# A change to a kernel

A Trainium2 kernel in Tile. Each change is traced through the code before it is run; then its result is given, and at the end why.

## The inputs

From the reference program:

~~~python
D_MODEL = 1024
BATCH = 1
SEQ = 1024
DEPTH = 1
HEAD_DIM = 64
ATTN_HEADS_PER_GROUP = 8
DILATED_GROUPS = ((128, 1), (512, 4), (2048, 16))
N_GROUPS = 3
ATTN_WIDTH = ATTN_HEADS_PER_GROUP * HEAD_DIM
N_ATTN_HEADS = N_GROUPS * ATTN_HEADS_PER_GROUP
QBLOCK = 128
N_BUCKETS = 32
MAX_DISTANCE = 2048
RWKV_HEADS = 8
RWKV_HEAD_SIZE = 64
RWKV_WIDTH = RWKV_HEADS * RWKV_HEAD_SIZE
DECAY_LORA = 64
AAA_LORA = 64
GN_EPS = 64e-5
RMS_EPS = 1e-6
QKV_COLS = 3 * N_GROUPS * ATTN_WIDTH
OFF_ATTN_GATE = QKV_COLS
OFF_RWKV = OFF_ATTN_GATE + ATTN_WIDTH
RWKV_SHIFT_COLS = 3 * RWKV_WIDTH + DECAY_LORA + AAA_LORA
OFF_RWKV_GATE = OFF_RWKV + RWKV_SHIFT_COLS
OFF_MERGE = OFF_RWKV_GATE + RWKV_WIDTH
IN_COLS = OFF_MERGE + 2 * D_MODEL
DEPTH_2 = 2
N_A_LAYERS = DEPTH_2 // 2
N_B_LAYERS = DEPTH_2 - N_A_LAYERS
CHUNK = 128
A_WIDTH = 2 * D_MODEL
A_GROUPS = 8
A_GROUP_CH = A_WIDTH // A_GROUPS
N_Q_HEADS = D_MODEL // HEAD_DIM
N_KV_HEADS = 4
Q_PER_KV = N_Q_HEADS // N_KV_HEADS
def setup_inputs(seed=0):
    out = dict(first_inputs(seed))
    for name, value in second_inputs(seed + 1).items():
        if name != "x":
            out[name + "_2"] = value
    return out
def setup_inputs(seed=0):
    import zlib
    import numpy as np
    out = dict(_drawn_inputs(seed))
    spreads = {}
    factors = {'rwkv_ln_b': 5.25, 'a_ln_g_2': 2.926, 'a_ln_b_2': 6.997}
    for name, (base, spread) in spreads.items():
        noise = np.random.default_rng([zlib.crc32(name.encode()), seed]).standard_normal(out[name].shape)
        drawn = base * np.exp(spread * noise) if base else spread * noise
        out[name] = __import__('jax').numpy.asarray(drawn.astype(out[name].dtype))
    for name, factor in factors.items():
        out[name] = (out[name] * factor).astype(out[name].dtype)
    return out
~~~

## The kernel

This version passes the check below. Parts that the changes do not touch are left out, as marked.

~~~python
import math
from contextlib import ExitStack
import numpy as np
import concourse.bass as bass
import concourse.tile as tile
from concourse import mybir
F32 = mybir.dt.float32
F32R = mybir.dt.float32r
I32 = mybir.dt.int32
AF = mybir.ActivationFunctionType
ALU = mybir.AluOpType
AX = mybir.AxisListType
PSUM = bass.MemoryType.PSUM
DRAM = bass.MemoryType.DRAM
T = 1024
D = 1024
NEG = -1.0e30
DECAY = 0.5 * math.exp(-0.5)
DILATIONS = (1, 4, 16)
STEPS = 128
NG_LATE = 5
C_ID, C_TRI, C_MASK, C_ONES, C_I2, C_HS, C_CAU, C_IB = 0, 128, 256, 384, 512, 576, 640, 768
C_END = 1024
def t5_bucket(dist):
    d = np.maximum(np.asarray(dist), 0)
    ratio = np.log(np.maximum(d, 1).astype(np.float32) / 16) / np.float32(math.log(2048 / 16))
    large = 16 + (ratio * 16).astype(np.int32)
    large = np.minimum(large, 31)
    return np.where(d < 16, d, large).astype(np.int32)
# ... lines 30 to 62 left out
    def __init__(self, wait=2):
        self.gens = []
        self.wait = wait
        self.left = 0
    def add(self, g):
        self.gens.append(g)
    def tick(self):
        if self.left > 0:
            self.left -= 1
            return
        w = self.step()
        self.left = (w or self.wait) - 1
    def step(self):
        while self.gens:
            try:
                return next(self.gens[0]) or self.wait
            except StopIteration:
                self.gens.pop(0)
        return 0
class Bag:
    def __init__(self):
        self.gens = []
    def add(self, g):
        self.gens.append([0, g])
    def tick(self):
        for e in list(self.gens):
            if e[0] > 0:
                e[0] -= 1
            else:
                self.advance(e)
    def advance(self, e):
        try:
            e[0] = (next(e[1]) or 2) - 1
        except StopIteration:
            self.gens.remove(e)
    def step(self):
        if self.gens:
            self.advance(self.gens[0])
        return 0
class Core:
    def __init__(self, tc, I, out):
        self.tc, self.nc, self.I, self.out = tc, tc.nc, I, out
        self.lanes = []
        self.jit = None
        self.ticks = 0
        self.late = []
        self.mms = 0
    def s2(self, name, dtype=F32, parts=128):
        t = self.S2.tile([parts, 512], dtype, tag="s2", name=name)
        return t
    def s4(self, name, dtype=F32, parts=128):
        t = self.S4.tile([parts, 1024], dtype, tag="s4", name=name)
        return t
    def bank(self, name="pb"):
        t = self.pb.tile([128, 512], F32, tag="b", name=name)
        return t
    def store(self, dst, src, n=4):
        self.late.append([n, dst, src])
    def flush(self):
        for _, dst, src in self.late:
            self.nc.sync.dma_start(dst, src)
        self.late = []
    def tick(self):
        self.ticks += 1
        for e in self.late:
            e[0] -= 1
        while self.late and self.late[0][0] <= 0:
            _, dst, src = self.late.pop(0)
            self.nc.sync.dma_start(dst, src)
        self.w_step()
        for ln in list(self.lanes):
            ln.tick()
        if self.jit is not None:
            self.jit()
    def drain(self, *lanes):
        while any(ln.gens for ln in lanes):
            for ln in lanes:
                ln.step()
    NRAW = 2
    def w_setup(self, pieces):
        self.pieces = pieces
        self.wr, self.wh = {}, {}
        self.w_dma, self.w_split, self.w_half = 0, 0, 0
        self.w_live = {}
        self.w_cap = {"f": 2, "t": 4, "k": 3, "k4": 4}
    def w_load(self):
        i = self.w_dma
        ap, kind, gain = self.pieces[i]
        t = self.s4("wraw")
        a, b = ap.shape[1], ap.shape[2]
        self.nc.sync.dma_start(t.rearrange("p (a b) -> p a b", a=a), ap)
        self.wr[i] = (t, a, b)
        self.w_dma += 1
# ... lines 156 to 159 left out
        _, kind, gain = self.pieces[i]
# ... lines 161 to 167 left out
        his, los, _, _ = self.wh[i]
# ... lines 169 to 178 left out
    def w_can_load(self):
        return self.w_dma < len(self.pieces) and self.w_dma - self.NRAW < self.w_split
    def w_can_split(self):
        if self.w_split >= self.w_dma:
            return False
        kind = self.pieces[self.w_split][1]
        return self.w_half > 0 or self.w_live.get(kind, 0) < self.w_cap[kind]
    def w_step(self):
        while self.w_can_load():
            self.w_load()
        if self.w_can_split():
            self.w_split_half()
    def w_get(self, i):
        while self.w_split <= i:
            while self.w_can_load():
                self.w_load()
            assert self.w_can_split(), (i, self.w_split, self.w_live)
            self.w_split_half()
        his, los, a, b = self.wh[i]
        m = a // 2
        def at(k):
            s = slice((k % m) * b, (k % m) * b + b)
            return his[k // m][:, s], los[k // m][:, s]
        return at
    def w_free(self, i):
        del self.wh[i]
        self.w_live[self.pieces[i][1]] -= 1
    def mm(self, ps, KT, op, after=None):
        nc = self.nc
        n, last = 0, 3 * KT - 1
        for k in range(KT):
            lh, ll, rh, rl = op(k)
            for a, b in ((lh, rh), (lh, rl), (ll, rh)):
                nc.tensor.matmul(ps, lhsT=a, rhs=b, start=(n == 0), stop=(n == last))
                n += 1
                if n % 4 == 0 and n <= last:
                    self.tick()
            if after is not None:
                after(k)
    def group(self, i, act, KT, half, evac, off=0):
        w = self.w_get(i)
        ps = self.pd.tile([128, 512], F32, tag="pd", name="pd")
        def op(k):
            wh, wl = w(k)
            ah, al = act(k, half)
            return wh[:, off:off + 128], wl[:, off:off + 128], ah, al
        self.mm(ps, KT, op)
        evac(ps, half)
        self.tick()
    def group_t(self, i0, act, KT, tt, evac, after=None, free=False):
        ps = self.pd.tile([128, 512], F32, tag="pd", name="pd")
        def op(k):
            wh, wl = self.w_get(i0 + k // 2)(k % 2)
            ah, al = act(k, tt)
            return ah, al, wh, wl
        def aft(k):
            if free and k % 2:
                self.w_free(i0 + k // 2)
            if after is not None:
                after(k)
# ... lines 239 to 241 left out
    def rsqrt(self, pool, x, out=None, n=3):
        nc = self.nc
        shp = list(x.shape)
        y = pool.tile(shp, F32, tag="nt_0", name="nt_0")
        nc.vector.tensor_scalar(out=y.bitcast(I32), in0=x.bitcast(I32), scalar1=-0.5, scalar2=1597463007.0,
                                op0=ALU.mult, op1=ALU.add)
        for i in range(n):
            a = pool.tile(shp, F32, tag="nt_a", name="nt_a")
            nc.vector.tensor_tensor(out=a, in0=y, in1=y, op=ALU.mult)
            b = pool.tile(shp, F32, tag="nt_b", name="nt_b")
            nc.vector.scalar_tensor_tensor(out=b, in0=a, scalar=-0.5, in1=x, op0=ALU.mult, op1=ALU.mult)
            y2 = out if out is not None and i == n - 1 else pool.tile(shp, F32, tag="nt_y", name="nt_y")
# ... lines 254 to 256 left out
    def rms(self, ss, out=None):
        ms = self.sm.tile(list(ss.shape), F32, tag="ms", name="ms")
        self.nc.vector.tensor_scalar(out=ms, in0=ss, scalar1=1.0 / D, scalar2=1e-6, op0=ALU.mult, op1=ALU.add)
        return self.rsqrt(self.sm, ms, out)
    def a8(self, name, dtype=F32R):
        t = self.A.tile([128, 4, 512], dtype, tag="a8", name=name)
        return t
    @staticmethod
    def act_views(hi, lo):
        def f(k, half):
            return hi[half, k // 4][:, k % 4, :], lo[half, k // 4][:, k % 4, :]
        def t(k, tt):
            s = slice((tt % 4) * 128, (tt % 4) * 128 + 128)
            return hi[tt // 4, k // 4][:, k % 4, s], lo[tt // 4, k // 4][:, k % 4, s]
        return f, t
# ... lines 272 to 286 left out
class Rwkv(Core):
    S4_LIM = 13
    def load_params(self):
        nc, I = self.nc, self.I
        def col(name, n):
            t = self.const.tile([128, n], F32, name="p_" + name)
            src = I[name]
            if name == "rwkv_r_k":
                src = src.rearrange("o h d -> o (h d)")
            nc.sync.dma_start(t, src.rearrange("o (c p) -> p (o c)", p=128))
            return t
        def fix(name, src, a, b):
            t = self.const.tile([128, src.shape[1]], F32, name=name)
            nc.gpsimd.tensor_scalar(out=t, in0=src, scalar1=a, scalar2=b, op0=ALU.mult, op1=ALU.add)
            return t
# ... lines 302 to 312 left out
    def rw_setup(self):
        nc, I = self.nc, self.I
# ... lines 315 to 321 left out
        for i in range(2):
# ... lines 323 to 325 left out
            ks = self.const.tile([128, 4, 2, 2], F32, name=f"KS{i}")
# ... lines 327 to 332 left out
        self.OR = self.dram.tile([4, 128, T], F32, name="OR")
# ... lines 334 to 338 left out
    def rw_lanes(self):
        return [self.lane_b, self.lane_i, self.lane_f]
    def rw_pump(self, cond):
        while not cond():
            for ln in self.rw_lanes():
                ln.step()
    def rw_add(self, p):
        self.lane_f.add(self.rw_front(p, 0))
        self.lane_f.add(self.rw_front(p, 1))
    def f4(self, name):
        while self.n4 + self.inv_need >= self.S4_LIM:
            yield 1
        self.n4 += 1
        t = self.s4(name)
        return t
    def shift_evac(self, dst, mcol, after=None):
        nc = self.nc
        carry = self.sm.tile([128, 1], F32, tag="carry", name="carry")
        def evac(ps, half):
            s = slice(512 * half, 512 * half + 512)
            m, om = self.mix[:, mcol:mcol + 1], self.omix[:, mcol:mcol + 1]
            A = self.s2("shA")
# ... lines 361 to 373 left out
    def rw_front(self, p, hf):
# ... lines 375 to 380 left out
        GAM, KS, TT = self.GAM, self.KS[par], self.TT[par]
        K = self.K
# ... lines 383 to 408 left out
        AR = ARt.rearrange("p (c a e t) -> p c a e t", a=2, e=2, t=64)
        BKt = yield from self.f4("BK")
        BK = BKt.rearrange("p (c x) -> p c x", x=256)
# ... lines 412 to 421 left out
        gC = self.sm.tile([128, 8], F32, tag="gC", name="gC", bufs=4)
# ... lines 423 to 441 left out
        for e in range(2):
            o = 0 if e else 64
            km = self.sm.tile([128, 4, 2], F32, tag="km", name="km")
            nc.vector.tensor_scalar(out=km[o:o + 64], in0=n2[o:o + 64, :, e, :], scalar1=1e-24, scalar2=None, op0=ALU.max)
            kr = self.sm.tile([128, 4, 2], F32, tag="kr", name="kr")
# ... lines 447 to 456 left out
        UV = UVt.rearrange("p (c e h d) -> p c e h d", c=4, e=2, h=2)
# ... lines 458 to 471 left out
        BS = BSt.rearrange("p (c e h d) -> p c e h d", c=4, e=2, h=2)
# ... lines 473 to 484 left out
        GA_ = GAt.rearrange("p (e c h t) -> p e c h t", e=2, c=4, h=2)
        GR_ = GRt.rearrange("p (e c h t) -> p e c h t", e=2, c=4, h=2)
# ... lines 487 to 524 left out
    def rw_inv(self, p, hf, d):
        nc = self.nc
        TT = self.TT[hf]
        GA_ = d["GA"]
        Gt = self.s2("Gd")
        Gd = Gt[:, 0:256].rearrange("p (n t) -> p n t", t=32)
        TN = Gt[:, 256:512].rearrange("p (n t) -> p n t", t=32)
# ... lines 532 to 540 left out
        X = Xt[:, 0:256].rearrange("p (a b) -> p a b", b=32)
# ... lines 542 to 544 left out
        U = Ut.rearrange("p (a b) -> p a b", b=32)
# ... lines 546 to 566 left out
    def rw_back(self, p, hf, d):
# ... lines 568 to 570 left out
        K = self.K
# ... lines 572 to 575 left out
        ps = pp()
# ... lines 577 to 584 left out
        Z = Zt[:, 0:256].rearrange("p (c h t) -> p c h t", c=4, h=2)
# ... lines 586 to 588 left out
        ps = pp()
# ... lines 590 to 619 left out
        NT = NTt.rearrange("p (c e t) -> p e c t", e=2, t=64)
# ... lines 621 to 640 left out
        S = self.S
        ps = pp()
        pS = ps.rearrange("p (c t) -> p c t", t=64)
        for c in range(8):
# ... lines 645 to 652 left out
            for h in range(2):
                hs = slice(64 * h, 64 * h + 64)
                nc.tensor.matmul(pS[hs, c, :], lhsT=BS[:, c // 2, c % 2, h, :], rhs=UV[:, c // 2, c % 2, h, :],
                                 start=True, stop=False)
            for h in range(2):
                hs = slice(64 * h, 64 * h + 64)
                nc.tensor.matmul(pS[hs, c, :], lhsT=NT[hs, c % 2, c // 2, :], rhs=S[hs, c, :], start=False, stop=True)
            nc.vector.tensor_scalar(out=nxt, in0=pS[:, c, :], scalar1=gC[:, c:c + 1], scalar2=None, op0=ALU.mult)
            yield 1
        yt = self.s2("yd")
        yd = yt.rearrange("p (c h d) -> p c h d", c=4, h=2)
        mu = self.sm.tile([128, 2, 4], F32, tag="gmu", name="gmu")
        for h in range(2):
            ps = pp()
            pY = ps[:, 0:256].rearrange("p (c d) -> p c d", d=64)
            hs = slice(64 * h, 64 * h + 64)
            for c in range(4):
                for e in range(2):
                    nc.tensor.matmul(pY[64 * e:64 * e + 64, c, :], lhsT=Rv[:, c, e, h, :], rhs=UV[:, c, e, h, :],
                                     start=True, stop=False)
                for e in range(2):
                    nc.tensor.matmul(pY[64 * e:64 * e + 64, c, :], lhsT=Rp[hs, e, c, :], rhs=S[hs, 2 * c + e, :],
                                     start=False, stop=True)
            sm = self.sm.tile([128, 4], F32, tag="gsum", name="gsum")
            nc.vector.tensor_reduce(out=sm, in_=pY, axis=AX.X, op=ALU.add)
# ... lines 678 to 685 left out
        vs = self.sm.tile([128, 4, 2], F32, tag="gvs", name="gvs")
        nc.vector.tensor_reduce(out=vs, in_=ysq, axis=AX.X, op=ALU.add)
        var = self.sm.tile([128, 4, 2], F32, tag="gvar", name="gvar")
# ... lines 689 to 692 left out
        ps = pp()
# ... lines 694 to 696 left out
        nc.scalar.activation(out=o1, in_=ps, func=AF.Identity, scale=self.ln_w[:, p:p + 1], bias=self.ln_b[:, p:p + 1])
        nc.gpsimd.tensor_tensor(out=o1, in0=o1, in1=bv, op=ALU.add)
        self.store(self.OR[p][:, 512 * hf:512 * hf + 512], o1, 6)
        yield
class Attn(Rwkv):
    def att_setup(self):
        self.pipe, self.to_norm, self.depth, self.pace = [], [], 1, (4, 4)
        self.att_O = {}
        self.SD = self.dram.tile([4, 3, 2, 2, T], F32, name="SD")
        self.WD = self.dram.tile([4, 3, 2, T], F32, name="WD")
        self.OA = self.dram.tile([4, 128, T], F32, name="OA")
        self.lane_a, self.lane_m = Lane(2), Lane(4)
    def att_bias(self):
        nc, I = self.nc, self.I
        hot = self.s4("hot")
        nc.sync.dma_start(hot[0:33, 0:768], I["const_hot"].rearrange("b g e -> b (g e)"))
        F = self.s4("Fb")
        tab = self.s2("tab")
        nc.gpsimd.memset(tab[32:33, 0:24], NEG)
        nc.sync.dma_start(tab[0:32, 0:24], I["rel_bias"])
        yield 6
        FD = self.FD = self.dram.tile([3, 8, 64, 256], F32, name="FD")
        for g in range(3):
            ps = self.bank()
            nc.tensor.matmul(ps[0:8, 0:256], lhsT=tab[0:33, 8 * g:8 * g + 8], rhs=hot[0:33, 256 * g:256 * g + 256],
                             start=True, stop=True)
            nc.vector.tensor_copy(out=F[0:8, 256 * g:256 * g + 256], in_=ps[0:8, 0:256])
            yield 1
# ... lines 725 to 727 left out
    def att_bias_load(self):
        nc, FD = self.nc, self.FD
        base = FD[0, 0, 0:1, :]
        self.BT = []
        for g in range(3):
            t = self.s4("BT")
            b = t[:, 0:768].rearrange("p (n k) -> p n k", n=4)
            for h in range(2):
                src = bass.AP(tensor=base.tensor, offset=base.offset + 16384 * (8 * g + h) + 63,
                              ap=[[255, 64], [32768, 4], [1, 192]])
                nc.sync.dma_start(b[64 * h:64 * h + 64], src)
            self.BT.append(b)
    @staticmethod
    def perm(t, dil):
        return t.rearrange("p (r l) -> p l r", r=dil)
    def att_evac(self, dst, dil, scale):
        nc = self.nc
        def evac(ps, half):
            n = 512 // dil
            if dil == 1:
                o, i = dst[:, 512 * half:512 * half + 512], ps
            else:
                o = self.perm(dst, dil)[:, n * half:n * half + n, :]
                i = ps.rearrange("p (l r) -> p l r", r=dil)
            if half == 0 or scale is not None:
                nc.scalar.activation(out=o, in_=i, func=AF.Copy, scale=1.0 if scale is None else scale)
            else:
                nc.vector.tensor_copy(out=o, in_=i)
        return evac
    def att_v(self, u):
        nc = self.nc
        Vt = self.s4("V")
        V = Vt.rearrange("p (i c) -> p i c", i=8)
        u["V"] = [(V, 0), (V, 64)]
        for q in range(2):
            ps = self.bank()
            for j in range(4):
                i = 4 * q + j
# ... lines 766 to 769 left out
            else:
                nc.scalar.copy(out=V[:, 4 * q:4 * q + 4, :], in_=pv)
            yield
    def att_Q(self, u, b):
        nc = self.nc
        q, k, L = u["q"], u["k"], u["L"]
        ps = self.bank()
        nks, cols = [], []
        for s in range(2):
            sb = 2 * b + s
            nk = 64 * (min((64 * sb % L) // 64, 2) + 1)
            end = 192 * (s + 1) if L > 64 or s == 0 else 256
            nks.append(nk)
            cols.append(slice(end - nk, end))
            for h in range(2):
                hs = slice(64 * h, 64 * h + 64)
                nc.tensor.matmul(ps[hs, cols[s]], lhsT=q[hs, 64 * sb:64 * sb + 64],
                                 rhs=k[hs, 64 * sb + 64 - nk:64 * sb + 64], start=True, stop=True)
        return dict(u=u, b=b, ps=ps, nk=nks, cols=cols)
    def att_S(self, it):
        nc = self.nc
        u, b, ps, nks, cols = it["u"], it["b"], it.pop("ps"), it["nk"], it["cols"]
        BT, ST = u["bias"], u["ST"]
        sb = slice(2 * b, 2 * b + 2)
        Sx = self.s2("Sx")
        Pt = it["P"] = self.s2("P")
        for s in range(2):
            nc.vector.tensor_tensor_reduce(out=Sx[:, cols[s]], in0=ps[:, cols[s]], in1=BT[:, 192 - nks[s]:192], scale=-1.0,
                                           scalar=3.0e38, op0=ALU.add, op1=ALU.min, accum_out=ST[:, 0, 2 * b + s:2 * b + s + 1])
        if "nsink" in u:
            nc.vector.tensor_scalar(out=ST[:, 0, sb], in0=ST[:, 0, sb], scalar1=u["nsink"], scalar2=None, op0=ALU.min)
        for s in range(2):
            nc.scalar.activation(out=Pt[:, cols[s]], in_=Sx[:, cols[s]], func=AF.Exp, scale=-1.0,
                                 bias=ST[:, 0, 2 * b + s:2 * b + s + 1], accum_out=ST[:, 1, 2 * b + s:2 * b + s + 1])
        self.att_norm()
        if "nsink" in u:
            es = self.sm.tile([128, 2], F32, tag="es", name="es", bufs=3)
            nc.scalar.activation(out=es, in_=ST[:, 0, sb], func=AF.Exp, bias=u["sink"])
            it["es"] = es
            self.to_norm.append(it)
    def att_norm(self):
        nc = self.nc
        while self.to_norm:
            it = self.to_norm.pop()
            es, b = it["es"], it["b"]
            nc.vector.tensor_tensor(out=es, in0=es, in1=it["u"]["ST"][:, 1, 2 * b:2 * b + 2], op=ALU.add)
            rd = self.sm.tile([128, 2], F32, tag="rd", name="rd", bufs=3)
            nc.vector.reciprocal(out=rd, in_=es)
            for s, c in enumerate(it["cols"]):
                nc.vector.tensor_scalar(out=it["P"][:, c], in0=it["P"][:, c], scalar1=rd[:, s:s + 1], scalar2=None, op0=ALU.mult)
    def att_B(self, it):
        nc = self.nc
        Pt, nk = it["P"], it["nk"]
        ps = self.bank()
        PT = self.s2("PT")
        it["PT"] = PT
        tr = lambda x, m=128: nc.tensor.transpose(ps[0:m, 128 * x:128 * x + 128], Pt[:, 128 * x:128 * x + m], self.ident)
        if nk == [64, 128]:
            tr(1, 64)
            tr(2)
            nc.scalar.copy(out=PT[0:64, 128:256], in_=ps[0:64, 128:256])
            nc.scalar.copy(out=PT[:, 256:384], in_=ps[:, 256:384])
        elif nk == [64, 64]:
            tr(1)
            nc.vector.tensor_copy(out=PT[:, 128:256], in_=ps[:, 128:256])
        else:
            tr(0)
            tr(1)
            tr(2)
            nc.scalar.copy(out=PT[:, 0:384], in_=ps[:, 0:384])
    def att_C(self, it):
        nc = self.nc
        u, b, PT, nk = it["u"], it["b"], it["PT"], it["nk"]
        if b == 0:
            u["O"] = [self.bank("psO"), self.bank("psO")]
        lo, hi, full = slice(0, 64), slice(64, 128), slice(0, 128)
        if nk == [64, 64]:
            plan = [[(1, lo, b)], [(1, hi, b)]]
        else:
            plan = [[(1, lo, b)], [(2, full, b)]]
            if nk[0] == 192:
                plan = [[(0, full, b - 1), (1, lo, b)], [(2, full, b), (1, hi, b - 1)]]
        for s in range(2):
            n = len(plan[s])
            for i, (blk, rows, vt) in enumerate(plan[s]):
                for h in range(2):
                    V, c = u["V"][h]
                    nc.tensor.matmul(u["O"][s][64 * h:64 * h + 64, 64 * b:64 * b + 64], lhsT=V[rows, vt, c:c + 64],
                                     rhs=PT[rows, 128 * blk + 64 * h:128 * blk + 64 * h + 64], start=(i == 0), stop=(i == n - 1))
        if b == 7:
            Og = self.s4("Og")
            Ov = Og.rearrange("p (b s q) -> p s b q", b=8, s=2)
            for s in range(2):
                src = u["O"][s].rearrange("p (b q) -> p b q", q=64)
                if s:
                    nc.vector.tensor_copy(out=Ov[:, s], in_=src)
                else:
                    nc.scalar.copy(out=Ov[:, s], in_=src)
            u["end"](u, Og)
    def att_end1(self, u, Og):
        nc = self.nc
        p, g = u["p"], u["g"]
        self.att_O.setdefault(p, {})[g] = Og
        ps = self.bank()
        nc.tensor.transpose(ps[0:32, 0:128], u["STt"], self.ident)
        stt = self.s2("stt")
        nc.vector.tensor_copy(out=stt[0:32, 0:128], in_=ps[0:32, 0:128])
        for ms in range(2):
            self.store(self.SD[p, g, ms].rearrange("h (s q) -> s h q", q=64),
                       stt[16 * ms:16 * ms + 16, 0:128].rearrange("s (h q) -> s h q", h=2), 3)
        if g == 2:
            self.lane_m.add(self.att_merge(p))
    def att_begin(self):
        while self.lane_i.gens or self.lane_b.gens:
            yield 1
        self.att_bias_load()
        yield 6
    def att_unit(self, u):
        if "bias" not in u:
            u["bias"] = self.BT[u["g"]][:, u["p"], :]
        t = self.sm.tile([128, 32], F32, tag="ST", name="ST", bufs=3)
        u["STt"] = t
        u["ST"] = t.rearrange("p (m s) -> p m s", m=2)
        for b in range(8):
            if len(self.pipe) > self.depth:
                self.att_C(self.pipe.pop(0))
            it = self.att_Q(u, b)
            if len(self.pipe) >= self.depth:
                self.att_B(self.pipe[-self.depth])
            self.att_S(it)
            self.pipe.append(it)
            yield self.pace[b % 2]
    def att_flush(self):
        self.att_norm()
        while self.pipe:
            if "PT" in self.pipe[0]:
                self.att_C(self.pipe.pop(0))
            rest = [it for it in self.pipe if "PT" not in it]
            if rest:
                self.att_B(rest[0])
            yield self.pace[0]
    def att_merge(self, p):
# ... lines 912 to 917 left out
        SD = self.SD[p]
# ... lines 919 to 927 left out
        for g in (1, 2):
            dil = DILATIONS[g]
            nc.gpsimd.tensor_copy(out=nat[:, :, g, :].rearrange("p m (l r) -> p m l r", r=dil),
                                  in_=raw[:, :, g, :].rearrange("p m (r l) -> p m l r", r=dil))
        nc.gpsimd.tensor_copy(out=nat[:, :, 0, :], in_=raw[:, :, 0, :])
        yield 4
        wt, wst = self.s2("mw"), self.s2("mws")
# ... lines 935 to 951 left out
        O = self.att_O.pop(p)
        for g in range(3):
# ... lines 954 to 958 left out
            if g == 0:
                nc.gpsimd.tensor_tensor(out=O[0], in0=O[0], in1=Wb, op=ALU.mult)
            else:
                wv = Wb.rearrange("p (l r) -> p l r", r=dil)
                nc.gpsimd.tensor_tensor(out=wv, in0=self.perm(O[g], dil), in1=wv, op=ALU.mult)
                nc.gpsimd.tensor_tensor(out=O[0], in0=O[0], in1=Wb, op=ALU.add)
            yield 3
        if p < 3:
# ... lines 967 to 972 left out
class Kernel(Attn):
    def setup(self, es):
        tc, nc, I = self.tc, self.nc, self.I
        P = lambda n, b, **k: es.enter_context(tc.tile_pool(name=n, bufs=b, **k))
# ... lines 977 to 985 left out
        self.K = self.const.tile([128, C_END], F32, name="K")
        self.ident = self.K[:, C_ID:C_ID + 128]
        dt = lambda name, shape: self.dram.tile(shape, F32, name=name)
        self.SZR, self.SZA = dt("SZR", [4, 128, T]), dt("SZA", [4, 128, T])
        self.GT = dt("GT", [16, 128, T])
        by_half = lambda name, n: [dt(f"{name}{h}", [n, 128, 512]) for h in range(2)]
        self.Y = by_half("Y", 16)
        self.X1, self.X2 = dt("X1", [T, D]), dt("X2", [T, D])
        self.lane_n = Bag()
        self.att_done = set()
    def plan(self):
        I = self.I
        km = lambda ap: ap.rearrange("(k p) f -> p k f", p=128)
        w_in = km(I["w_in"][0])
        pc = []
        self.first = {}
        def fm(name, view, cols, gain=None):
            self.first[name] = len(pc)
            for c in cols:
                pc.append((view[:, :, c:c + 128], "f", gain))
        def tm(name, view, KT, kind):
            self.first[name] = len(pc)
            n = view.shape[2]
            for c in range(0, n, 512):
                for k in range(0, KT, 2):
                    pc.append((view[:, k:k + 2, c:c + 512], kind, None))
        self.order_g = list(range(57, 57 + NG_LATE))
        zg = list(range(53, 57)) + list(range(36, 40)) + list(range(57 + NG_LATE, 73))
        order = [52]
        n = len(zg)
        for p in range(4):
            order += [40 + p, 44 + p, 48 + p] + zg[n * p // 4:n * (p + 1) // 4]
# ... lines 1018 to 1021 left out
        def up(name, key):
            self.first[key] = len(pc)
            v = km(I[name][0])
            for c in range(0, 1024, 256):
                pc.append((v[:, :, c:c + 256], "k", None))
        def proj(name, KT, half, key, last="k"):
            self.first[key, half] = len(pc)
            v = km(I[name][0])
            for c in (0, 512):
                for k in range(0, KT, 2):
                    pc.append((v[:, k:k + 2, c:c + 512], last if half and c else "k", None))
# ... lines 1033 to 1040 left out
        for half in range(2):
            proj("a_w_out_2", 16, half, "a_out")
        self.first["bkv"] = len(pc)
        for name in ("w_v_2", "w_k_2") * 2:
            for c in (0, 128):
# ... lines 1046 to 1051 left out
    def bc_row(self, name):
        t = self.s4("row")
        self.nc.sync.dma_start(t, self.I[name].to_broadcast([128, 1024]))
        return t
    def phase0(self):
        nc, I = self.nc, self.I
        xt = {}
        def load(tt):
            t = self.s4("xt")
            nc.sync.dma_start(t, I["x"][0, 128 * tt:128 * tt + 128, :])
            xt[tt] = t
# ... lines 1063 to 1072 left out
        def steps(t0):
            xh = []
            ss = self.sm.tile([128, 2], F32, tag="ss", name="ss")
# ... lines 1076 to 1098 left out
    def ev_g(self, dst):
        nc = self.nc
        def evac(ps, half):
            t = self.s2("gt")
            nc.scalar.activation(out=t, in_=ps, func=AF.Tanh, scale=0.5)
            self.store(dst[:, 512 * half:512 * half + 512], t)
        return evac
# ... lines 1106 to 1111 left out
        def ev_low():
            def after(s):
                nc.scalar.activation(out=self.low[0:64, s], in_=self.low[0:64, s], func=AF.Tanh)
            return self.shift_evac(self.low, 12, after)
        def ev_z(dst):
            def evac(ps, half):
                t = self.s2("zt")
                nc.scalar.activation(out=t, in_=ps, func=AF.Tanh, scale=0.5)
                nc.vector.scalar_tensor_tensor(out=t, in0=t, scalar=1.0, in1=ps, op0=ALU.add, op1=ALU.mult)
                self.store(dst[:, 512 * half:512 * half + 512], t)
            return evac
# ... lines 1123 to 1180 left out
        self.lane_a.wait, self.pace = 1, (2, 2)
# ... lines 1182 to 1204 left out
    def gate_setup(self):
# ... lines 1206 to 1209 left out
        def start():
            for half in range(2):
                h, l = self.a8("or_hi"), self.a8("or_lo")
                self.or_h[half, 0], self.or_l[half, 0] = h, l
                for pr in range(4):
                    self.lane_g.add(self.gated(self.OR, self.SZR, half, pr, h[:, pr, :], l[:, pr, :], None, self.or_done))
                    yield 4
        self.lane_g.add(start())
    def split(self, src, hi, lo, scale=None):
        nc = self.nc
        nc.scalar.activation(out=hi, in_=src, func=AF.Copy)
        nc.vector.tensor_tensor(out=lo, in0=src, in1=hi.bitcast(F32), op=ALU.subtract)
# ... lines 1222 to 1226 left out
        both = [(f, half) for f in range(4, 8) for half in range(2)]
        seq = [("r", f, half) for f, half in lead + both] + [("a", f, half) for f, half in lead + both]
        def gate(n):
            if n < 32:
                t = self.s2("gate")
                key, f, half = seq[n]
                nc.sync.dma_start(t, self.GT[f + 8 * (key == "r")][:, 512 * half:512 * half + 512])
                gts[n] = t
        def ev_r(n):
            f = seq[n][1]
            def evac(ps, half):
                if f % 4 == 0:
                    m1[half, f // 4] = self.a8("m1", F32)
                nc.vector.scalar_tensor_tensor(out=m1[half, f // 4][:, f % 4, :], in0=gts.pop(n), scalar=1.0, in1=ps,
                                               op0=ALU.add, op1=ALU.mult)
            return evac
# ... lines 1243 to 1266 left out
        def mg_split():
            g, (h, l) = late.pop(0)
            nc.scalar.activation(out=h, in_=g, func=AF.Copy, scale=0.5)
            nc.vector.scalar_tensor_tensor(out=l, in0=g, scalar=0.5, in1=h.bitcast(F32), op0=ALU.mult, op1=ALU.subtract)
        hi, lo = {}, {}
# ... lines 1272 to 1290 left out
        act, _ = self.act_views(self.or_h, self.or_l)
# ... lines 1292 to 1310 left out
    def out_proj(self, name, KT, post, xsrc, xdst, nxt, act):
# ... lines 1312 to 1316 left out
        KP = KT // 2
        def run(half, lanes):
            self.lanes = lanes
            og, x = {}, {}
            ss = self.sm.tile([128, 2, 4], F32, tag="oss", name="oss")
            for c in range(2):
                i0 = self.first[name, half] + c * KP
                ps = [self.pd.tile([128, 512], F32, tag="pd", name="pd") for _ in range(2)] + [self.bank() for _ in range(2)]
# ... lines 1325 to 1339 left out
                def load_x(j):
                    if nxt is not None:
                        x[j] = self.s4("xr")
                    elif j % 2 == 0:
                        xp = self.a8("xr", F32).rearrange("p k t -> p (k t)")
                        x[j], x[j + 1] = xp[:, 0:1024], xp[:, 1024:2048]
                    tt = 4 * half + j
                    nc.sync.dma_start(x[j], xsrc[128 * tt:128 * tt + 128, :])
# ... lines 1348 to 1367 left out
        def last(tt, og, x, ss):
            st = self.sm.tile([128, 1], F32, tag="lst", name="lst")
            nc.vector.tensor_tensor(out=st, in0=ss[:, 0], in1=ss[:, 1], op=ALU.add)
            r = self.rms(st)
            for h in range(2):
                s = slice(512 * h, 512 * h + 512)
                nc.vector.scalar_tensor_tensor(out=x[:, s], in0=og[h], scalar=r, in1=x[:, s], op0=ALU.mult, op1=ALU.add)
                nc.sync.dma_start(xdst[128 * tt:128 * tt + 128, s], x[:, s])
        def norm(half, og, x, ss):
            yield 2
            r = self.sm.tile([128, 4], F32, tag="or", name="or")
            st = self.sm.tile([128, 4], F32, tag="ost", name="ost")
            nc.vector.tensor_tensor(out=st, in0=ss[:, 0], in1=ss[:, 1], op=ALU.add)
            self.rms(st, r)
            sv = self.sm.tile([128, 2, 4], F32, tag="osv", name="osv")
# ... lines 1383 to 1396 left out
            r2 = self.sm.tile([128, 4], F32, tag="or2", name="or2")
            nc.vector.tensor_tensor(out=st, in0=sv[:, 0], in1=sv[:, 1], op=ALU.add)
            self.rms(st, r2)
            def scaled(j):
                for h in range(2):
                    xs = x[j][:, 512 * h:512 * h + 512]
                    if gnext is None:
                        nc.vector.tensor_scalar(out=og[h, j], in0=xs, scalar1=r2[:, j:j + 1], scalar2=None, op0=ALU.mult)
                    else:
                        nc.vector.scalar_tensor_tensor(out=og[h, j], in0=xs, scalar=r2[:, j:j + 1],
                                                       in1=gnext[:, 512 * h:512 * h + 512], op0=ALU.mult, op1=ALU.mult)
# ... lines 1408 to 1415 left out
    def stream(self, src, KT, in_a):
        nc = self.nc
        KP = KT // 2
# ... lines 1419 to 1421 left out
        def load():
            half, q = divmod(st["load"], KP)
            t = self.s4("yraw")
            nc.sync.dma_start(t.rearrange("p (k t) -> p k t", k=2), src[half][2 * q:2 * q + 2].rearrange("k p t -> p k t"))
            raw[st["load"]] = t
            st["load"] += 1
# ... lines 1428 to 1445 left out
        def jit():
            st["wait"] -= 1
            if st["wait"] <= 0 and st["split"] < min(self.jit_limit, 2 * KP):
                split()
                st["wait"] = 3
        def act(k, half):
            while (half, k) not in hl:
                split()
            return hl[half, k]
        self.jit = jit
        return act
    def gmlp_prep(self):
        nc, I = self.nc, self.I
        self.WC = self.s4("WC")
        WC = self.WC.rearrange("p (g t) -> p g t", g=8)
        for q in range(2):
# ... lines 1462 to 1464 left out
            yield 6
            ps = self.bank()
            for g in range(4):
                nc.tensor.transpose(ps[:, 128 * g:128 * g + 128], ws[:, g, :], self.ident)
# ... lines 1469 to 1473 left out
        for q in range(2):
            nc.sync.dma_start(self.RQ[q][1:2, :], I["a_b_s_2"][:, 4 * q:4 * q + 4].rearrange("o g t -> o (g t)"))
            ps = self.bank()
            nc.tensor.matmul(ps[0:1, :], lhsT=self.K[:, C_CAU + 127:C_CAU + 128], rhs=self.WC[:, 512 * q:512 * q + 512],
                             start=True, stop=True)
            nc.vector.tensor_copy(out=self.RQ[q][0:1, :], in_=ps[0:1, :])
            yield
        for q in range(4):
            nc.gpsimd.memset(self.LQ[q][0:2, :], 1.0)
            nc.sync.dma_start(self.LQ[q][0:1, :], I["a_ln_b_2"][:, 512 * q:512 * q + 512])
        self.hg = self.const.tile([128, 16], F32, name="hg")
        nc.sync.dma_start(self.hg, I["a_ln_g_2"].rearrange("o (c p) -> p (o c)", p=128))
        nc.gpsimd.tensor_scalar(out=self.hg, in0=self.hg, scalar1=0.5, scalar2=None, op0=ALU.mult)
        yield
    def phase3(self):
# ... lines 1489 to 1493 left out
        V = {}
        bst = self.const.tile([128, 8, 4, 6], F32, name="bst")
        def vt(tt, q):
            if (tt, q // 2) not in V:
                V[tt, q // 2] = self.s4("V")
            return V[tt, q // 2][:, 512 * (q % 2):512 * (q % 2) + 512]
        def ln(tt):
            mv = self.sm.tile([128, 2], F32, tag="mv", name="mv")
            nc.vector.bn_aggr(out=mv, in_=bst[:, tt].rearrange("p a b -> p (a b)"))
            var = self.sm.tile([128, 1], F32, tag="lv", name="lv")
            nc.vector.tensor_scalar(out=var, in0=mv[:, 1:2], scalar1=1e-6, scalar2=None, op0=ALU.add)
            r = self.rsqrt(self.sm, var)
            yield 1
            for q in range(4):
                v = vt(tt, q)
                nc.vector.tensor_scalar(out=v, in0=v, scalar1=mv[:, 0:1], scalar2=r, op0=ALU.subtract, op1=ALU.mult)
                if q % 2:
                    yield 1
# ... lines 1512 to 1514 left out
        for q in range(4):
            def ev(ps, tt, q=q):
                v = vt(tt, q)
                nc.scalar.activation(out=v, in_=ps, func=AF.Gelu_apprx_tanh)
                nc.vector.bn_stats(out=bst[:, tt, q, :], in_=v)
                if q == 3:
                    lane_l.add(ln(tt))
            for tt in range(8):
                while tt not in done:
                    self.lane_n.step()
                self.group_t(i0 + 4 * q, self.act_t, 8, tt, ev, free=(tt == 7))
# ... lines 1526 to 1529 left out
        WC = self.WC.rearrange("p (g t) -> p g t", g=8)
        i0 = self.first["a_zu"]
        def spatial(ct, out):
            g = ct // 2
            psq = self.bank()
            nc.tensor.matmul(psq[:, 0:128], lhsT=self.LQ[ct // 4][0:2, 128 * (ct % 4):128 * (ct % 4) + 128],
                             rhs=self.RQ[g // 4][0:2, 128 * (g % 4):128 * (g % 4) + 128], start=True, stop=True)
            Q = self.s2("Q")
            nc.scalar.activation(out=Q[:, 0:128], in_=psq[:, 0:128], func=AF.Copy, scale=0.5)
            out["Q"] = Q
            yield 1
            for half in range(2):
                ps = self.bank()
                for j in range(4):
                    tt = 4 * half + j
                    v = V[tt, ct // 8]
                    nc.tensor.matmul(ps[:, 128 * j:128 * j + 128], lhsT=v[:, 128 * (ct % 8):128 * (ct % 8) + 128],
                                     rhs=WC[:, g, :], start=True, stop=True)
                    if j % 2:
                        yield 1
                out[half] = ps
        for ct in range(16):
# ... lines 1552 to 1554 left out
            def ev_z(ps, half):
                t = self.s2("tz")
                nc.scalar.activation(out=t, in_=ps, func=AF.Tanh, scale=0.5)
                nc.vector.scalar_tensor_tensor(out=t, in0=t, scalar=1.0, in1=ps, op0=ALU.add, op1=ALU.mult)
                tz[half] = t
            def ev_u(ps, half):
                t = self.s2("u")
                nc.scalar.activation(out=t, in_=ps, func=AF.Gelu_apprx_tanh)
                nc.gpsimd.tensor_tensor(out=t, in0=t, in1=tz[half], op=ALU.mult)
                y = self.s2("y")
                nc.vector.scalar_tensor_tensor(out=y.rearrange("p (n t) -> p n t", n=4),
                                               in0=sp[half].rearrange("p (n t) -> p n t", n=4), scalar=self.hg[:, ct:ct + 1],
                                               in1=sp["Q"][:, 0:128].unsqueeze(1).to_broadcast([128, 4, 128]),
                                               op0=ALU.mult, op1=ALU.add)
                nc.vector.tensor_tensor(out=y, in0=y, in1=t, op=ALU.mult)
                self.store(self.Y[half][ct], y)
            order = [(0, 0), (0, 1), (1, 0), (1, 1)]
            if ct == 15:
# ... lines 1573 to 1576 left out
                self.jit_limit = 2
            for n, (j, half) in enumerate(order):
                if n == 1 and ct == 15 or n == 2 and ct < 15:
                    if ct == 0:
# ... lines 1581 to 1595 left out
    def _late(self, lane, ev, sp):
        def f(ps, half):
            while half not in sp:
                lane.step()
            ev(ps, half)
        return f
    def swa_prep(self):
        nc, I = self.nc, self.I
        t = self.s2("swa")
        nc.sync.dma_start(t[:, 0:384], I["const_swa"].rearrange("p a k -> p (a k)"))
        sl = self.const.tile([128, 8], F32, name="slope")
        nc.sync.dma_start(sl, I["const_slope"])
        self.sink = self.const.tile([128, 8], F32, name="sink")
        self.nsink = self.const.tile([128, 8], F32, name="nsink")
        for h in range(2):
            nc.sync.dma_start(self.sink[64 * h:64 * h + 64, :],
                              I["b_sinks_2"].rearrange("o (p h) -> h o p", h=2)[h].to_broadcast([64, 8]))
        yield 6
        nc.gpsimd.tensor_scalar(out=self.nsink, in0=self.sink, scalar1=-1.0, scalar2=None, op0=ALU.mult)
        self.B2 = []
        for q in range(2):
            b = self.s4("B2")
            for j in range(4):
                p = 4 * q + j
                nc.vector.scalar_tensor_tensor(out=b[:, 192 * j:192 * j + 192], in0=t[:, 0:192], scalar=sl[:, p:p + 1],
                                               in1=t[:, 192:384], op0=ALU.mult, op1=ALU.add)
                self.B2.append(b[:, 192 * j:192 * j + 192])
            yield 1
    def phase4(self):
        nc = self.nc
        lane_w = Lane(2)
        self.lane_a = Lane(1)
        self.pipe, self.depth, self.pace = [], 3, (2, 3)
        self.lanes = [self.lane_n, lane_w, self.lane_a]
        lane_w.add(self.swa_prep())
        act, done = self.act_f, self.act_done
        i0 = self.first["bkv"]
        us = [dict(vT=self.s4("vT")) for _ in range(2)]
        K2 = [self.s4("K2") for _ in range(4)]
        def ev_k(j):
            def evac(ps, half):
                s = slice(512 * half, 512 * half + 512)
                for a in range(2):
                    src = ps[64 * a:64 * a + 64, :]
                    for b in range(2):
                        if b:
                            nc.vector.tensor_copy(out=K2[2 * j + a][64 * b:64 * b + 64, s], in_=src)
                        else:
                            nc.scalar.copy(out=K2[2 * j + a][64 * b:64 * b + 64, s], in_=src)
            return evac
        for half in range(2):
            if half:
                self.drain(self.lane_n)
            for n in range(4):
                j = n % 2
                ev = ev_k(j) if n > 1 else self.att_evac(us[j]["vT"], 1, None)
                i = i0 + 4 * half + n
                self.group(i, act, 8, half, ev)
# ... lines 1654 to 1658 left out
        yb = {}
        def end(u, Og):
            self.Oh[u["p"]] = Og
        def make_z(p):
            def ev_z(ps, half):
                while p not in self.Oh:
                    self.lane_a.step()
                s = slice(512 * half, 512 * half + 512)
                t = self.s2("tz")
                nc.scalar.activation(out=t, in_=ps, func=AF.Tanh, scale=0.5)
# ... lines 1669 to 1677 left out
        for n, c in enumerate(self.order_b):
# ... lines 1679 to 1683 left out
            if c < 8:
# ... lines 1685 to 1687 left out
                V = us[kv // 2]["V"][0][0]
# ... lines 1689 to 1693 left out
        self.flush()
        self.out3 = self.out_proj("b_out", 8, "b_post_g_2", self.X2, self.out, None, lambda k, half: yb[k, half])
        for half in range(2):
            self.out3(half, [self.lane_n])
        self.drain(self.lane_n)
        self.flush()
    def run(self):
        with self.tc.manual_schedule(), ExitStack() as es:
            self.setup(es)
            nc, I = self.nc, self.I
            self.kvg = self.const.tile([128, 8], F32, name="kvg")
            self.bpg = self.const.tile([128, 8], F32, name="bpg")
            self.plan()
            self.phase0()
            nc.sync.dma_start(self.kvg, I["kv_norm_g_2"].rearrange("(k p) -> p k", p=128))
# ... lines 1709 to 1714 left out
INS = ["x", "pre_norm_gain", "w_in", "rel_bias", "rwkv_shift_mix", "rwkv_w0", "rwkv_w_up", "rwkv_a0", "rwkv_a_up",
# ... lines 1716 to 1718 left out
def kernel_body(tc, I, out):
    Kernel(tc, I, out).run()
def kernel(**inputs):
# ... lines 1722 to 1724 left out
    arrays, I = {}, {}
    values = {name: np.ascontiguousarray(inputs[name]) for name in INS}
    values.update(shape_constants())
    for name, a in values.items():
        arrays[f"in_{name}_dram"] = a
        I[name] = nc.dram_tensor(f"in_{name}_dram", a.shape, mybir.dt.from_np(a.dtype), kind="ExternalInput").ap()
    out = nc.dram_tensor("out_0_dram", (1, T, D), F32, kind="ExternalOutput").ap()
# ... lines 1732 to 1736 left out
~~~

## The check

Each version is built for the chip and then run in the instruction-level simulator with its race detector on. The run must end, and the outputs must be finite and agree with the reference within bounds. A version can fail by a data race, a semaphore race, a deadlock, NaN or inf, wrong values, a read of memory that it has not written, or a refusal by the build. The simulator fills memory that was never written with NaN and refuses most reads of bytes that still belong to an earlier tile. Tile gives a tile its slot at its first write; tiles of one tag take their slots in the order in which the code first writes them, while other ready work may be reordered; a deadlock over slots is found when the kernel is built.

## Change 1, to the kernel above

~~~diff
--- before.py
+++ after.py
@@ -821,50 +821,48 @@
         nc = self.nc
         Pt, nk = it["P"], it["nk"]
         ps = self.bank()
-        PT = self.s2("PT")
-        it["PT"] = PT
+        PT = it["PT"] = self.PTs[self.pt_n % len(self.PTs)]
+        self.pt_n += 1
+        lo, hi = slice(0, 64), slice(64, 128)
         tr = lambda x, m=128: nc.tensor.transpose(ps[0:m, 128 * x:128 * x + 128], Pt[:, 128 * x:128 * x + m], self.ident)
-        if nk == [64, 128]:
+        if nk == [64, 64]:
+            tr(1)
+            nc.gpsimd.memset(PT[lo, 384:512], 0.0)
+            nc.scalar.copy(out=PT[hi, 384:512], in_=ps[hi, 128:256])
+        elif nk == [64, 128]:
             tr(1, 64)
             tr(2)
-            nc.scalar.copy(out=PT[0:64, 128:256], in_=ps[0:64, 128:256])
-            nc.scalar.copy(out=PT[:, 256:384], in_=ps[:, 256:384])
-        elif nk == [64, 64]:
-            tr(1)
-            nc.vector.tensor_copy(out=PT[:, 128:256], in_=ps[:, 128:256])
+            nc.scalar.copy(out=PT[:, 384:512], in_=ps[:, 256:384])
         else:
             tr(0)
             tr(1)
             tr(2)
-            nc.scalar.copy(out=PT[:, 0:384], in_=ps[:, 0:384])
+            b2 = lambda t, n: t[:, 0:128 * n].rearrange("p (a x) -> p a x", x=128)[:, 0:n:n - 1, :]
+            nc.scalar.copy(out=b2(PT, 4), in_=b2(ps, 3))
+            nc.scalar.copy(out=PT[hi, 128:256], in_=ps[hi, 128:256])
+        nc.scalar.copy(out=PT[lo, 256:384], in_=ps[lo, 128:256])
     def att_C(self, it):
         nc = self.nc
         u, b, PT, nk = it["u"], it["b"], it["PT"], it["nk"]
+        if b % 4 == 0:
+            u["O"] = self.bank("psO")
         if b == 0:
-            u["O"] = [self.bank("psO"), self.bank("psO")]
-        lo, hi, full = slice(0, 64), slice(64, 128), slice(0, 128)
-        if nk == [64, 64]:
-            plan = [[(1, lo, b)], [(1, hi, b)]]
-        else:
-            plan = [[(1, lo, b)], [(2, full, b)]]
-            if nk[0] == 192:
-                plan = [[(0, full, b - 1), (1, lo, b)], [(2, full, b), (1, hi, b - 1)]]
-        for s in range(2):
-            n = len(plan[s])
-            for i, (blk, rows, vt) in enumerate(plan[s]):
-                for h in range(2):
-                    V, c = u["V"][h]
-                    nc.tensor.matmul(u["O"][s][64 * h:64 * h + 64, 64 * b:64 * b + 64], lhsT=V[rows, vt, c:c + 64],
-                                     rhs=PT[rows, 128 * blk + 64 * h:128 * blk + 64 * h + 64], start=(i == 0), stop=(i == n - 1))
+            u["Og"] = self.s4("Og")
+        O = lambda h: u["O"][64 * h:64 * h + 64, 128 * (b % 4):128 * (b % 4) + 128]
+        tiles = (0, 1) if nk[0] == 192 else (1,)
+        for t in tiles:
+            for h in range(2):
+                V, c = u["V"][h]
+                rhs = PT[:, 256 * t:256 * t + 256].rearrange("p (s x) -> p s x", s=2)[:, :, 64 * h:64 * h + 64]
+                nc.tensor.matmul(O(h).rearrange("p (s x) -> p s x", s=2), lhsT=V[:, b - 1 + t, c:c + 64], rhs=rhs,
+                                 start=t == tiles[0], stop=t == 1)
+        if b % 4 == 3:
+            Og = u["Og"]
+            if b == 7:
+                nc.vector.tensor_copy(out=Og[:, 512:1024], in_=u["O"])
+            else:
+                nc.scalar.copy(out=Og[:, 0:512], in_=u["O"])
         if b == 7:
-            Og = self.s4("Og")
-            Ov = Og.rearrange("p (b s q) -> p s b q", b=8, s=2)
-            for s in range(2):
-                src = u["O"][s].rearrange("p (b q) -> p b q", q=64)
-                if s:
-                    nc.vector.tensor_copy(out=Ov[:, s], in_=src)
-                else:
-                    nc.scalar.copy(out=Ov[:, s], in_=src)
             u["end"](u, Og)
     def att_end1(self, u, Og):
         nc = self.nc
@@ -879,10 +877,16 @@
                        stt[16 * ms:16 * ms + 16, 0:128].rearrange("s (h q) -> s h q", h=2), 3)
         if g == 2:
             self.lane_m.add(self.att_merge(p))
+    def att_zero(self, n):
+        self.PTs, self.pt_n = [self.s2("PT") for _ in range(n)], 0
+        for t in self.PTs:
+            self.nc.gpsimd.memset(t[0:64, 128:256], 0.0)
+            self.nc.gpsimd.memset(t[64:128, 256:384], 0.0)
     def att_begin(self):
         while self.lane_i.gens or self.lane_b.gens:
             yield 1
         self.att_bias_load()
+        self.att_zero(3)
         yield 6
     def att_unit(self, u):
         if "bias" not in u:
@@ -1626,6 +1630,7 @@
         lane_w = Lane(2)
         self.lane_a = Lane(1)
         self.pipe, self.depth, self.pace = [], 3, (2, 3)
+        self.att_zero(3)
         self.lanes = [self.lane_n, lane_w, self.lane_a]
         lane_w.add(self.swa_prep())
         act, done = self.act_f, self.act_done
~~~

### Trace

1. Hunks.
- `att_B`: `PT` is no longer a fresh `s2` tile; it is `self.PTs[self.pt_n % 3]`. The layout becomes four 128-column blocks. A GpSimd memset and ScalarE copies write it from one `bank()` tile.
- `att_C`: one bank `u["O"]` per four `b`; `Og` (`s4`) is created at `b == 0`; matmuls take all 128 rows of `PT` with a `[128, 2, 64]` rhs; evacuation at `b` = 3 and 7.
- `att_zero(n)`: three long-lived tiles of tag `s2`, with zeros in `[0:64, 128:256]` and `[64:128, 256:384]`.
- `att_begin` and `phase4` call `att_zero(3)`.

2. Layout of `P` from `att_Q`. For `L > 64`, `end = 192 * (s + 1)`. With `nk == [192, 192]`, s=0 has columns 0:192, keys of sub-blocks 2b-2, 2b-1, 2b; s=1 has 192:384, sub-blocks 2b-1, 2b, 2b+1. After the transposes: block 0 = s0 against V tile b-1, full; block 1 low = s0 against V tile b low, block 1 high = s1 against V tile b-1 high; block 2 = s1 against V tile b, full. Values of `nk`: `64*sb % L` is 0 at an even `sb`, giving [64,128]; L=64 gives [64,64]; otherwise sb=2b≥2 gives [192,192]. For L=256: sb 0,1 → [64,128], sb 2,3 → [192,192], sb 4,5 → [64,128]. The three branches cover these.

3. Does the new layout give the same sum? `att_C` with t=0 reads `PT[:, 0:256]` against `V[:, b-1]`; t=1 reads `PT[:, 256:512]` against `V[:, b]`.
- [192,192]: `b2(PT, 4)` is blocks 0 and 3 (`0:4:3`), `b2(ps, 3)` is blocks 0 and 2 (`0:3:2`). So PT block 0 = s0/V b-1, block 3 = s1/V b. Block 1 high = `ps[hi, 128:256]`, low zero. Block 2 low = `ps[lo, 128:256]`, high zero. This matches the old plan term by term.
- [64,128]: columns 128:192 and 256:384; `tr(1, 64)` writes `ps[0:64, 128:256]`, read only as `ps[lo, 128:256]`. Block 3 = `ps[:, 256:384]`. Only t=1 is read, and all its 256 columns are written or zero.
- [64,64]: s0 at 128:192, s1 at 192:256. Block 2 low = s0, block 3 high = s1, block 3 low zeroed by the memset on each use, so remains of another branch do not survive.
The zero regions `[lo, 128:256]` and `[hi, 256:384]` are written by no line of `att_B`. The V rows multiplied by zero are rows that `att_v` writes in whole tiles `V[:, 4q:4q+4, :]`, finite.

4. Output layout. `O(h)` is columns `128*(b%4) + 64*s + q`; `Og` column `512*(b//4) + 128*(b%4) + 64*s + q` = `128*b + 64*s + q`, equal to the old `(b s q)` order. Accumulation: h=0 and h=1 sit in partitions 0:64 and 64:128; the Trainium skill, PSUM — Partial Sum Buffer, states that a first matmul clears bits only in the quadrants it writes, and leaves data alone. So the h=1 start leaves h=0's open group intact, and a later `b` clears bits only over finished columns. `Og` is first written at b=3, read after b=7. Operands: memset is on SBUF, copies keep their partitions, everything fp32.

5. The rotation: how many `PT` are live in program order? `PTs` are now persistent tiles, so a write emitted before an earlier item's read is a plain overwrite that the dependency tracking orders faithfully and wrongly. In `att_unit`: `if len(pipe) > depth: att_C(pop(0))`, then `att_B(pipe[-depth])`, then append.
Depth 1 (`att_setup`): b=0 append it0; b=1 B(it0) slot 0; b=2 C(it0), B(it1) slot 1; b=3 C(it1), B(it2) slot 2; b=4 C(it2), B(it3) slot 0. One live at a time.
Depth 3 (`phase4`): b=0..2 append; b=3 len 3, B(pipe[-3] = it0) slot 0, len 4; b=4 C(it0), len 3, B(it1) slot 1; b=5 C(it1), B(it2) slot 2; b=6 C(it2), B(it3) slot 0. Again one live: after the pop `pipe[-3]` is `pipe[0]`. Three slots suffice.
`att_flush`, depth 3: pipe [a with PT, b, c, d]: C(a), B(b); C(b), B(c); C(c), B(d); C(d). One live again. The key `"PT"` is still set in `att_B`. A unit following another unit continues with `pt_n`; no C is emitted after a B that reuses its tile.

6. Cross-engine order on the persistent tiles. ScalarE copies and the GpSimd memset write after TensorE's read of three items back, and TensorE reads after them; all are tracked accesses to one pool tile, with semaphores generated by Tile. The memset `PT[lo, 384:512]` and the copy `PT[hi, 384:512]` are on disjoint partitions. `ps` in `att_B` is now read by ScalarE only, so no two readers share the bank. `u["O"]` is read by one engine after its last matmul; b=4 takes a new `bank`. No manual waits go with the removed blocks.

7. Slots. Tag `b`: before, two `psO` banks were live from b=0 to b=7; now one, with a second only while the copy at b=3 finishes. Pressure falls.
Tag `s2`: before, each `PT` lived from its `att_B` to its `att_C`, one or two at once; now three are held from the memset in `att_zero` to the last `att_C`. Growth is one to two slots. In `phase4` the first three are released by then, their last reads lying in the earlier attention, and the new three are held while `Sx`, four `P`, `swa`, `tz` and the tiles of `lane_n` (`og`) compete.
Tag `s4`: `Og` takes its slot at b=3's C instead of b=7's, four items earlier. In `phase4` it sits beside `vT`/`V`, four `K2`, two `B2`, `wraw` and older `Og` in `self.Oh`; in the first attention beside three `BT` and `att_O`. The `bufs` values are in `setup`, and the other holders in `phase1`, `phase4` and `out_proj`, all left out; the total cannot be formed.

8. Order of first use. `att_zero(3)` in `att_begin` follows `att_bias_load`, which creates `self.BT`; `att_unit` reads `self.BT`, so `att_begin` precedes any unit and `PTs` exist and are zeroed before the first `att_B`. In `phase4` the call stands before any unit is added; `self.pipe` is reset on the line above.

9. Weighing. Values, layout, written bytes and accumulation all close on printed lines. The riskiest new access is the reuse of a `PTs` tile at depth 3 with only three tiles; it is closed by `self.att_C(self.pipe.pop(0))` standing before `self.att_B(self.pipe[-self.depth])`, which leaves one tile live. What remains possible is a slot deadlock on `s2` or `s4` from the longer lifetimes, which the printed lines do not show. The forecast is a pass.

Verdict before the run: it passes the check (chance of passing: 72 in 100).

### Result

The version passed the check.

## Why change 1 passed

A near version failed with a data race:

~~~text
PsumBankConflict: PSUM bank conflict (core 0): PE WRITE(psO_7383) and the earlier PE WRITE(psO_7383) both use PSUM bank 3, partitions 0-31, and nothing orders them: the earlier instruction is PE instruction #4056 and engine PE is only synchronized with PE instructions through #4039. PSUM collision: two Tensor Engine matmuls from different row tiles (stationary operands at SBUF partitions 0 and 64, tiling mode 64x64) write the same PSUM bank quadrant (partitions 0-63 and 0-63) without ordering. The PE array runs different row tiles of one tiling mode concurrently; on trn2 this is NRT error 1004 (PSUM_COLLISION) at 4 or more fp32 columns per matmul and silently wrong sums at 1-2 columns.
[cut]
~~~

From that version to this one (the hunks that bear on the fault; one other is left out):

~~~diff
--- before.py
+++ after.py
@@ -826,8 +826,9 @@
         lo, hi = slice(0, 64), slice(64, 128)
         tr = lambda x, m=128: nc.tensor.transpose(ps[0:m, 128 * x:128 * x + 128], Pt[:, 128 * x:128 * x + m], self.ident)
-        one = nk == [64, 128]
         if nk == [64, 64]:
             tr(1)
-        elif one:
+            nc.gpsimd.memset(PT[lo, 384:512], 0.0)
+            nc.scalar.copy(out=PT[hi, 384:512], in_=ps[hi, 128:256])
+        elif nk == [64, 128]:
             tr(1, 64)
             tr(2)
@@ -850,19 +850,11 @@
             u["Og"] = self.s4("Og")
         O = lambda h: u["O"][64 * h:64 * h + 64, 128 * (b % 4):128 * (b % 4) + 128]
-        if nk == [64, 64]:
-            for s, rows in enumerate((slice(0, 64), slice(64, 128))):
-                for h in range(2):
-                    V, c = u["V"][h]
-                    x = 256 - 128 * s + 64 * h
-                    nc.tensor.matmul(O(h)[:, 64 * s:64 * s + 64], lhsT=V[rows, b, c:c + 64], rhs=PT[rows, x:x + 64],
-                                     start=True, stop=True)
-        else:
-            tiles = (1,) if nk[0] == 64 else (0, 1)
-            for t in tiles:
-                for h in range(2):
-                    V, c = u["V"][h]
-                    rhs = PT[:, 256 * t:256 * t + 256].rearrange("p (s x) -> p s x", s=2)[:, :, 64 * h:64 * h + 64]
-                    nc.tensor.matmul(O(h).rearrange("p (s x) -> p s x", s=2), lhsT=V[:, b - 1 + t, c:c + 64], rhs=rhs,
-                                     start=t == tiles[0], stop=t == 1)
+        tiles = (0, 1) if nk[0] == 192 else (1,)
+        for t in tiles:
+            for h in range(2):
+                V, c = u["V"][h]
+                rhs = PT[:, 256 * t:256 * t + 256].rearrange("p (s x) -> p s x", s=2)[:, :, 64 * h:64 * h + 64]
+                nc.tensor.matmul(O(h).rearrange("p (s x) -> p s x", s=2), lhsT=V[:, b - 1 + t, c:c + 64], rhs=rhs,
+                                 start=t == tiles[0], stop=t == 1)
         if b % 4 == 3:
             Og = u["Og"]
~~~

The change moves both sub-blocks s=0 and s=1 into one bank `u["O"]`; before, `u["O"] = [self.bank("psO"), self.bank("psO")]` gave each s its own bank. The deciding rule comes from the Trainium skill, PSUM — Partial Sum Buffer, and the message repeats it: two TensorE writes from different row tiles of one tiling mode into one bank and quadrant collide, and queue order does not separate them.

This version holds because every matmul in `att_C` takes `lhsT=V[:, b - 1 + t, c:c + 64]` and all 128 rows of `PT`, so all start at SBUF partition 0 and no second row tile exists. The zeros make that sum right: `att_zero` for the two fixed regions, and `nc.gpsimd.memset(PT[lo, 384:512], 0.0)` for the `[64, 64]` case.

The near version kept `lhsT=V[rows, b, c:c + 64]` with `rows` 0:64 and then 64:128, both writing `O(h)`. That fits the message: stationary operands at partitions 0 and 64, tiling mode 64x64, output partitions 0-63 twice, tile `psO_7383`. The pair is likely s=0 and s=1 at h=0. In the original kernel the same `[64, 64]` plan, `(1, lo, b)` and `(1, hi, b)`, was protected by the separate bank per s.

On a chip. No chip run of this version is shown, and a pass in the simulator leaves that open.

The trace in hindsight. The forecast was right, but the trace did not test the risk that the near run shows. Steps 1 and 3 record that the matmuls take all 128 rows and that the memset zeroes block 3 low; these decide the case. Steps 4 and 6 checked accumulation bits and readers of the merged bank, but never asked whether different row tiles now write it. Step 9 ranked `PTs` reuse as riskiest instead.

One count in step 7 is too high: it lists four `P` in `phase4`, but at depth 3 `att_B(self.pipe[-self.depth])` reads the oldest `P` before `att_S` writes the next, so three are live in program order. The count does not bear on the result.

Step 7 rested on left-out `bufs` values; the pass settles that `s2` and `s4` build without a slot deadlock. Step 3's finite V rows and step 8's order of `att_begin` rested on left-out lines: part of `att_v`, and the code that starts `att_begin` and the units.

To carry over. When a change merges matmul outputs from separate PSUM banks into one, list for each matmul the start partition of `lhsT`, the tiling mode and the output quadrants: different row tiles of one tiling mode must not write one bank and quadrant unordered. Where full-row matmuls with zero padding replace them, check who zeroes each padded region in every branch.
